# A change to a kernel

A Trainium2 kernel in raw Bass. Each change is traced through the code before it is run; then its result is given, and at the end why.

## The inputs

From the reference program:

~~~python
D_MODEL = 1024
BATCH = 1
SEQ = 512
DEPTH = 2
ROPE_THETA = 10000.0
QBLOCK = 128
NORM_EPS = 1e-6
NEG_INF = -1e30
MLA_HEADS = 8
MLA_Q_LORA = 384
MLA_KV_LORA = 256
MLA_NOPE = 64
MLA_ROPE = 32
MLA_V = 64
SWA_HEADS = 8
SWA_KV_HEADS = 2
SWA_HD = 64
SWA_WINDOW = 128
DIFF_HEADS = 4
DIFF_HD = 64
FOX_HEADS = 8
FOX_HD = 64
FORGET_BIAS_MEAN = 3.0
EVEN_WIDTH = MLA_HEADS * MLA_V + SWA_HEADS * SWA_HD
ODD_WIDTH = DIFF_HEADS * 2 * DIFF_HD + FOX_HEADS * FOX_HD
EVEN_SPLITS = [MLA_Q_LORA, MLA_KV_LORA, MLA_ROPE, SWA_HEADS * SWA_HD,
               SWA_KV_HEADS * SWA_HD, SWA_KV_HEADS * SWA_HD, EVEN_WIDTH]
ODD_SPLITS = [DIFF_HEADS * 2 * DIFF_HD, DIFF_HEADS * 2 * DIFF_HD, DIFF_HEADS * 2 * DIFF_HD,
              FOX_HEADS * FOX_HD, FOX_HEADS * FOX_HD, FOX_HEADS * FOX_HD, FOX_HEADS, ODD_WIDTH]
EVEN_IN = sum(EVEN_SPLITS)
ODD_IN = sum(ODD_SPLITS)
DEPTH_2 = 1
HEAD_DIM = D_MODEL // 16
NSA_HEADS = 6
NSA_KV_GROUPS = 2
CMP_BLOCK = 32
CMP_STRIDE = 16
def setup_inputs(seed=0):
    out = dict(first_inputs(seed))
    for name, value in second_inputs(seed + 1).items():
        if name != "x":
            out[name + "_2"] = value
    return out
def setup_inputs(seed=0):
    import zlib
    import numpy as np
    out = dict(_drawn_inputs(seed))
    spreads = {}
    factors = {'b_ada': 2.783,
     'g_pre': 4.689,
     'g_post': 5.957,
     'ev_q_norm': 8.0,
     'ev_kv_norm': 8.0,
     'ev_sinks': 8.0,
     'od_subln': 8.0,
     'cmp_pos_2': 8.0,
     'w_ck1_2': 4.346,
     'w_ck2_2': 4.326,
     'hg_norm_w_2': 5.814,
     'rel_bias_2': 4.435}
    for name, (base, spread) in spreads.items():
        noise = np.random.default_rng([zlib.crc32(name.encode()), seed]).standard_normal(out[name].shape)
        drawn = base * np.exp(spread * noise) if base else spread * noise
        out[name] = jnp.asarray(drawn.astype(out[name].dtype))
    for name, factor in factors.items():
        out[name] = (out[name] * factor).astype(out[name].dtype)
    return out
~~~

## The kernel

This version passes the check below. Parts that the changes do not touch are left out, as marked.

~~~python
from contextlib import ExitStack
import math
import numpy as np
import concourse.bass as bass
from concourse import mybir
F32 = mybir.dt.float32
ALU = mybir.AluOpType
ACT = mybir.ActivationFunctionType
AX = mybir.AxisListType
P = 128
D = 1024
S = 512
T = S // P
KT = D // P
# ... lines 15 to 17 left out
MN = 64
# ... lines 19 to 23 left out
CB, CS = 32, 16
NC = (S - CB) // CS + 1
SBH, HGH = 4, 6
ALPHA = 2 ** 0.25
LN_EPS = 1e-5
# ... lines 29 to 37 stand in the diff
    n = np.maximum(dist, 0)
    large = 16 + (np.log(np.maximum(n, 1).astype(np.float32) / np.float32(16))
                  / np.float32(math.log(128 / 16)) * np.float32(16)).astype(np.int32)
# ... lines 41 to 44 left out
def constants():
# ... lines 46 to 54 left out
    c["causal"] = np.concatenate([zero, np.where(k <= q, 0, NEG).astype(np.float32)], 1)
    c["strict"] = np.concatenate([zero, np.where(k < q, 0, NEG).astype(np.float32)], 1)
    c["window"] = np.concatenate([np.where(k > q, 0, NEG), np.where(k <= q, 0, NEG)], 1).astype(np.float32)
# ... lines 58 to 64 stand in the diff
    c["levels"] = np.concatenate(lev, 1).astype(np.float32)
    end = np.arange(NC) * CS + CB - 1
    ok = (np.arange(S)[:, None] >= end[None, :]).astype(np.float32)
# ... lines 68 to 70 left out
def finish_tile(L, i):
    return [("mT", L, i, 0), ("mT", L, i, 1), ("y", L, i, 0), ("y", L, i, 1)]
def next_input(L, i):
    return [("hT", L, i, 0), ("hT", L, i, 1)]
EARLY = 5
# ... lines 76 to 114 left out
def filler_schedule(L):
    names = [t for _, tiles in FILLERS[L] for t in tiles]
    counts, done = [], []
    for n, steps in SPREAD[L]:
        mine, names = names[:n], names[n:]
# ... lines 120 to 139 left out
    def transposes(name):
        jobs.extend((name, i) for i in range(T))
# ... lines 142 to 241 left out
            kept["gate", c[2]] = slots[c]
            kept["ada"] = turn % RING
    return slots
# ... lines 245 to 251 stand in the diff
def two_block_kernel(nc, A, C, out):
    jobs, chunks, chunk_end = pr_plan()
    prn = {name: n for n, name in enumerate(jobs)}
    beside = {t for L in range(3) for _, tiles in FILLERS[L] for t in tiles}
    beside |= {("gate0", 0, 0), ("gate1", 0, 0), ("gate1", 0, 1), ("nz", 0)}
    bank_of, nth, per_bank, turn = [], [], [0] * 8, [0, 0]
    for name in jobs:
        few = name in beside or name[0] in ("kbT", "st", "mE", "ye") or name[:2] in (("mT", 2), ("y", 2))
# ... lines 260 to 264 left out
    with ExitStack() as ctx:
# ... lines 266 to 269 left out
        def sem(name):
            return ctx.enter_context(nc.semaphore(name))
        PR = [bank(f"PR{i}") for i in range(2)]
        SCB = ctx.enter_context(nc.psum_tensor("SC", [P, 1024], F32))
        PTB = ctx.enter_context(nc.psum_tensor("PT", [P, 1024], F32))
        SC = [SCB[:, 0:512], SCB[:, 512:1024]]
        PT = [PTB[:, 0:512], PTB[:, 512:1024]]
        GB = [v[:, :].rearrange("p (r n) -> p r n", r=2) for v in (SCB, PTB)]
        OB = [bank(f"OB{i}") for i in range(2)]
# ... lines 279 to 281 left out
        hT = sb("hT", [P, KT, S])
        tok = sb("tok", [P, T, D])
# ... lines 284 to 287 left out
        d1 = sb("d1", [P, 512])
        d2 = sb("d2", [P, 512])
        d3 = sb("d3", [P, 512])
# ... lines 291 to 312 left out
        ss = sb("ss", [P, 8])
        rv = sb("rv", [P, 8])
        rr = sb("rr", [P, 8])
        rt = sb("rt", [P, 8])
        lamr = sb("lamr", [P, 4, 64])
        lam = sb("lam", [P, 8])
# ... lines 319 to 325 left out
        arena = sb("arena", [P, 17984])
# ... lines 327 to 344 left out
        a2 = carve([("nqT", (3, S), P), ("ksT", (S,), P), ("kwT", (S,), P), ("vs", (T, P), P),
                    ("vw", (T, P), P), ("B", (NSH, S), P), ("sbq", (2, S), P), ("sbk", (2, S), P),
                    ("sbv", (T, 256), P), ("hgt", (T * NSH * NC,), P), ("hq", (3, S), P),
                    ("key", (3, S), P), ("b", (3, S), P), ("hi", (T, 384), P),
# ... lines 349 to 351 left out
        kvC = {n: arena[:, o:o + 1024].rearrange("p (g t) -> p g t", g=NG)
               for n, o in (("k", 6656), ("v", 7680))}
        relrow = arena[0:NSH, 16384:17024]
        onehot_r = arena[0:33, 17024:17664]
# ... lines 356 to 372 stand in the diff
        levels = grow[:, 0:GW]
        lng = arena[:, 7680:8704]
        lnb = arena[:, 8704:9728]
# ... lines 376 to 381 left out
        bgate = arena[:, 13440:14464]
# ... lines 383 to 390 left out
        pr_free = [sem(f"pr_free{i}") for i in range(8)]
# ... lines 392 to 399 left out
        hg_in = sem("hg_in")
# ... lines 401 to 406 left out
        act_seq = sem("act_seq")
# ... lines 408 to 412 left out
        sq_s = sem("sq_s")
# ... lines 414 to 427 left out
        mean_s = sem("mean_s")
# ... lines 429 to 444 left out
        y_s = sem("y_s")
        ye_s = sem("ye_s")
        yr_s = sem("yr_s")
# ... lines 448 to 457 stand in the diff
        po_v = sem("po_v")
        po_e = sem("po_e")
        plan = [attention_plan(L) for L in range(3)]
        s_no, v_no, g_no, last_v = {}, {}, {}, {}
        s_units, v_units = [], []
        for L in range(3):
            for g, (kind, i, vus) in enumerate(plan[L]):
                for j, sus in enumerate(vus):
                    v_no[L, g, j] = len(v_units)
# ... lines 467 to 476 left out
        def steps(L):
            mine = [v for v, e in enumerate(v_units) if e[0] == L]
# ... lines 479 to 531 left out
        def take(eng, name):
            p = prn[name]
            eng.wait_ge(pr_done, p + 1)
            return JB[bank_of[p]]
        def drained(eng, name):
            p = prn[name]
            for b in range(8):
                got = [q for q in range(max(0, p - 15), p + 1) if bank_of[q] == b]
                if got:
                    eng.wait_ge(pr_free[b], nth[got[-1]])
        def banks_back(eng, name):
            for b in range(2, 8):
                last = [q for q in range(prn[name] + 1) if bank_of[q] == b][-1]
                eng.wait_ge(pr_free[b], nth[last])
        def freed(eng, name):
            p = prn[name]
            eng.wait_ge(pr_free[bank_of[p]], nth[p])
        def used(eng, name):
            eng.wait_ge(pr_done, prn[name] + 1)
# ... lines 551 to 602 left out
        def _(sp):
            for n, c in enumerate(chunks):
# ... lines 605 to 607 left out
                if c == ("w", "gate0", 0):
                    used(sp, ("ukv", T - 1, 1))
                    sp.dma_start(bgate, rows(A["b_ada"], D, 2 * D)).then_inc(row_in, 16)
                    sp.dma_start(gpost, rows(A["g_post"], D)).then_inc(row_in, 16)
                    drained(sp, ("relrow", 1))
                    sp.dma_start(one, relrow).then_inc(rel_out, 16)
                if c == ("ada", 1, 4):
                    drained(sp, ("adag", 0, 1))
                    sp.dma_start(bgate, rows(A["b_ada"], D, ADA + 2 * D)).then_inc(row_in, 16)
                    sp.dma_start(gpost, rows(A["g_post"], D, D)).then_inc(row_in, 16)
                for where, src in chunk_parts(c)[2]:
# ... lines 619 to 622 left out
                    sp.dma_start(dst, src).then_inc(w_in[slot[c]], 16)
                if c == ("w", "fk"):
                    sp.wait_ge(rel_out, 16)
                    sp.dma_start(scr, bass.AP(one.tensor, one.offset, [[640, NSH], [0, P], [1, 640]])).then_inc(rep_out, 16)
# ... lines 627 to 640 left out
        def _(pe):
            count = [0]
            def begin(name):
# ... lines 644 to 646 left out
                if nth[p] > 1:
                    pe.wait_ge(pr_free[bank_of[p]], nth[p] - 1)
# ... lines 649 to 660 left out
            def feature_major(name, W, c0, m=P):
                b = begin(name)
                contract(b[0:m, :], lambda k: W[:, k, c0:c0 + m], lambda k: hT[:, k, :], KT).then_inc(pr_done, 1)
            def transposes(name, srcs, m=P):
                b = begin(name)
                for j, s in enumerate(srcs):
                    tr = pe.transpose(b[0:m, j * P:j * P + P], s, ident[:, :])
                tr.then_inc(pr_done, 1)
# ... lines 669 to 681 left out
            def tile_matmuls(name):
# ... lines 683 to 700 left out
                if kind == "ye":
# ... lines 702 to 704 left out
                    W = weights(("wo", 2, h))
                    b = begin(name)
                    for k in range(EARLY):
                        mm = pe.matmul(b[:, :], tok[:, i, k * P:k * P + P], W[:, k, :], start=(k == 0), stop=(k == EARLY - 1))
                        if k == EARLY - 1:
                            mm.then_inc(pr_done, 1)
# ... lines 711 to 715 left out
                W = None if kind in ("adac", "adag") else weights(("wo", L, h) if kind == "y" else chunk_of[name])
                b = begin(name)
                if kind == "adac":
# ... lines 719 to 722 left out
                    mm.then_inc(pr_done, 1)
# ... lines 724 to 732 left out
                if kind == "adas":
                    w = P // STRIPS
                    for k in range(KT):
# ... lines 736 to 738 left out
                        if k == KT - 1:
                            mm.then_inc(pr_done, 1)
# ... lines 741 to 743 left out
                for k in range(KT):
# ... lines 745 to 753 left out
                    if k == KT - 1:
                        mm.then_inc(pr_done, 1)
# ... lines 756 to 759 left out
            def make_hT(upto=KT, first=0):
# ... lines 761 to 764 left out
                if upto == KT:
                    drained(pe, ("hT", 0, KT - 1))
            def attention(L):
                def values(v):
# ... lines 769 to 781 left out
                    mm.then_inc(pv_done, 1)
# ... lines 783 to 821 left out
            def output_tile(i):
                b = begin(("mT", 2, i, 0))
                for k in range(EARLY, KT):
                    if k == EARLY:
                        pe.wait_ge(hof, i + 1)
                    tr = pe.transpose(b[:, (k - EARLY) * P:(k - EARLY + 1) * P], tok[:, i, k * P:k * P + P], ident[:, :])
                    if k == KT - 1:
                        tr.then_inc(pr_done, 1)
                    yield
                freed(pe, ("mT", 2, i, 0))
                for h in range(2):
                    W = weights(("wo", 2, h))
                    b = begin(("y", 2, i, h))
                    for k in range(EARLY, KT):
                        mm = pe.matmul(b[:, :], hT[:, k, i * P:i * P + P], W[:, k, :], start=(k == EARLY), stop=(k == KT - 1))
                        if k == KT - 1:
                            mm.then_inc(pr_done, 1)
                        yield
            def last_tile(L):
                pe.wait_ge(ob_free, g_no[L, len(plan[L]) - 1] + 1)
                pe.wait_ge(masked, sum(e[0] <= L for e in s_units))
                for r in range(2):
                    pe.wait_ge(pt_ev[r], (sum(e[0] <= L for e in v_units) + 1 - r) // 2)
# ... lines 845 to 854 left out
            for c in range(4):
                if c == 3:
                    make_hT(upto=HT_FIRST)
                W = weights(("ada", 0, c))
                b = begin(("adas", 0, c))
                w = P // STRIPS
                for k in range(KT):
                    j = k % STRIPS
                    mm = pe.matmul(b[w * j:w * j + w, :], cond[:, k:k + 1].to_broadcast([P, w]), W[:, k, :],
                                   start=(k < STRIPS), stop=(k >= KT - STRIPS))
                mm.then_inc(pr_done, 1)
                freed(pe, ("adas", 0, c))
                b = begin(("adac", 0, c))
                for m in range(4):
                    mm = pe.matmul(b[:, m:m + 1], (d1, d2)[c % 2][:, m * P:m * P + P], pick[:, :],
                                   start=True, stop=True)
                mm.then_inc(pr_done, 1)
            make_hT(first=HT_FIRST)
            W = weights(("w", "cq"))
            for i in range(T):
                token_major(("cq", i), W, i, 0, 384)
            W = weights(("w", "ckv"))
# ... lines 877 to 891 left out
            for w, src, K, n, tr_name, tile in (("uq", a0["cqT"], 3, 384, "mqT", qtok),
                                                ("ukv", a0["ckvT"], 2, 512, "mkT", ktok)):
                W = weights(("w", w))
# ... lines 895 to 903 left out
            def roped(name, n, nt, tile):
                W = weights(("w", name[0]))
# ... lines 906 to 924 left out
            W = weights(("w", "dv"))
# ... lines 926 to 932 left out
            W = weights(("w", "kvc"))
# ... lines 934 to 943 left out
            W = weights(("w", "kw"))
# ... lines 945 to 947 left out
            W = weights(("w", "nq"))
            for m in range(3):
                feature_major(("nq", m), W, m * P)
            for n, name in (("k", "ckh"), ("v", "cvh")):
                W = weights(("w", f"c{n}1"))
# ... lines 953 to 969 left out
            for r in range(2):
                pe.wait_ge(pt_ev[r], (len(v_units) + 1 - r) // 2)
            for c in range(T):
# ... lines 973 to 998 stand in the diff
                    if m == 0:
                        if c >= 2:
                            pe.wait_ge(hof, c - 1)
# ... lines 1002 to 1010 stand in the diff
                                       a2["hi"][:, c, h * MN:h * MN + MN],
                                       start=(c == 0), stop=(c == 0 or r == 1))
                    mm.then_inc(ho_done, 1)
                beside_it = output_tile(c - 1) if c else (None for name in heads_ahead(T - 1) for _ in tile_matmuls(name))
# ... lines 1015 to 1029 left out
                if c < T - 1:
                    drained(pe, ("kbT", c))
                    b = begin(("st", c))
                    for m in range(3):
                        mm = pe.matmul(b[:, m * P:m * P + P], kbT[:, m * P:m * P + P],
                                       a2["hi"][:, c, m * P:m * P + P], start=True, stop=True)
                    mm.then_inc(pr_done, 1)
# ... lines 1037 to 1039 left out
        def _(act):
            seen = Ticks()
            def link(ins):
                n = seen.next("act_seq")
                ins.then_inc(act_seq, 1)
                act.wait_ge(act_seq, n)
            def give(ins, s, value):
                ins.then_inc(s, 1)
                act.wait_ge(s, value)
            def release(ins, name):
                p = prn[name]
                give(ins, pr_free[bank_of[p]], nth[p])
            def hear(s, key):
                act.wait_ge(s, seen.next(key))
            def say(ins, s, key):
                give(ins, s, seen.next(key))
            def copy(dst, src, scale=1.0):
                return act.activation(dst, src, ACT.Copy, scale=scale)
            def rsqrt(n=1):
                hear(rs_v, "rs_v")
                link(act.activation(rr[:, 0:n], rv[:, 0:n], ACT.Ln))
                say(act.activation(rr[:, 0:n], rr[:, 0:n], ACT.Exp, scale=-0.5), rs_e, "rs_e")
# ... lines 1062 to 1075 left out
            def hT_even():
                act.wait_ge(mod_s, 1)
                for k in range(0, KT, 2):
                    b = take(act, ("hT", 0, k))
                    release(act.activation(hT[:, k, :], b[:, :], ACT.Identity, scale=acol[:, k:k + 1],
                                           bias=modc[:, k:k + 1]), ("hT", 0, k))
            def input_half(L, i):
# ... lines 1083 to 1088 left out
                else:
                    for k in range(4):
                        ins = act.activation(hT[:, k, t], b[:, k * P:k * P + P], ACT.Identity, scale=acol[:, k:k + 1],
                                             bias=modc[:, k:k + 1])
# ... lines 1093 to 1155 left out
            def forget_tile(m):
                key, u = a2["key"][:, m, :], a2["b"][:, m, :]
# ... lines 1158 to 1167 left out
            def attention(L):
# ... lines 1169 to 1175 left out
                def close_behind(v):
                    if v >= 1 and v_units[v - 1][0] == L and last_v[L, v_units[v - 1][1]] == v - 1 \
                            and v_units[v - 1][3][0][0] == "dif":
                        rsqrt(DH)
                    for chain in chains:
                        next(chain, None)
                for r_, (v, (_, g, j, sus), new) in enumerate(steps(L)):
                    for s in new:
# ... lines 1184 to 1200 left out
                        give(act.activation(pb[:, s % NP, 0:n], zm[:, s % 2, 0:n], ACT.Exp,
                                            bias=nmax[:, row, c:c + 1], scale=-1.0,
                                            accum_out=rsum[:, row, c:c + 1]), p_done, s + 1)
                        if su[0] == "swa":
                            link(act.activation(esink[:, row, c:c + 1], sink[:, 0, c:c + 1], ACT.Exp,
                                                bias=nmax[:, row, c:c + 1]))
# ... lines 1207 to 1214 left out
                    give(copy(pts[0:r, v % 2, 0:w], PT[v % 2][0:r, 0:w]), pt_ev[v % 2], v // 2 + 1)
                    if r_ < len(schedule[L][1]):
                        for name in schedule[L][1][r_]:
# ... lines 1218 to 1220 left out
                    if L == 2 and r_ in HG_EARLY:
                        exponentials(HG_EARLY.index(r_))
                close_behind(v)
# ... lines 1224 to 1242 stand in the diff
                for chain in chains:
                    for _ in chain:
                        pass
# ... lines 1246 to 1249 left out
                say(act.activation(stage[:, 0:D], tok[:, i, :], ACT.Square, accum_out=ss[:, 0:1]), sq_s, "sq_s")
                rsqrt()
# ... lines 1252 to 1256 left out
            for src in (A["c"], A["b_ada"][0:1, 0:2 * D], A["b_ada"][1:2, 0:2 * D], A["g_pre"],
                        A["ev_q_norm"], A["ev_kv_norm"], A["cmp_pos_2"][0]):
                n = int(np.prod(src.shape)) // P
                act.dma_start(vrows[at:at + n, :], bass.AP(src.tensor, src.offset, [[P, n], [1, P]])).then_inc(v_in, 16)
# ... lines 1261 to 1271 left out
            act.dma_start(lamr[:, :, :], bass.AP(A["od_lambda"].tensor, 0, [[0, P], [64, 4], [1, 64]])).then_inc(c_in, 16)
# ... lines 1273 to 1281 left out
            for name, nk, dst, g in (("cqT", 3, a0["cqT"], qn), ("ckvT", 2, a0["ckvT"], kvn)):
                for i in range(T):
                    b = take(act, (name, i))
                    for k in range(nk):
                        ins = act.activation(dst[:, k, i * P:i * P + P], b[:, k * P:k * P + P], ACT.Copy,
                                             scale=g[:, k:k + 1])
# ... lines 1288 to 1338 left out
            act.dma_start(levels, C["levels"]).then_inc(hg_in, 16)
            act.dma_start(hgnorm, rows(A["hg_norm_w_2"], 384)).then_inc(hg_in, 16)
# ... lines 1341 to 1356 left out
            for m in range(3):
                b = take(act, ("nq", m))
                release(copy(a2["nqT"][:, m, :], b[:, :], MN ** -0.5), ("nq", m))
            for _ in range(2):
                hear(ge_b, "ge_b")
                say(act.activation(d2[:, 0:NG * NC], d2[:, 0:NG * NC], ACT.Exp,
                                   scale=-2.0 * math.sqrt(2.0 / math.pi)), ge_a, "ge_a")
            tile_done(("nz", 0))
            attention(2)
# ... lines 1366 to 1372 stand in the diff
                        used(act, ("st", c - 1))
                    release(copy(kbT, b[:, 0:384]), ("kbT", c))
                if c:
# ... lines 1376 to 1390 stand in the diff
                freed(act, ("y", 2, i, h))
                ins = act.activation(tok[:, i, w], ybuf2[:, i % 2, w], ACT.Copy, accum_out=ss[:, 4 + h:5 + h])
                if h == 0:
                    link(ins)
            say(ins, ln_q, "ln_q")
            hear(ln_m, "ln_m")
            say(act.activation(tok[:, i, :], ybuf2[:, i % 2, :], ACT.Square, bias=lam[:, 7:8], accum_out=ss[:, 4:5]),
                ln_q, "ln_q")
            rsqrt()
        @block.gpsimd
        def _(pool):
            seen = Ticks()
            def own(ins):
                n = seen.next("pool_own")
                ins.then_inc(pool_own, 1)
                pool.wait_ge(pool_own, n)
# ... lines 1407 to 1413 left out
            def tt(dst, a, b, op):
                return pool.tensor_tensor(dst, a, b, op)
            def halves(v, l, off, ref=False):
                h = 1 << l
                dims = [list(d) for d in v.ap]
# ... lines 1419 to 1446 stand in the diff
                if i == 0:
                    pool.wait_ge(ln_in, 32)
                yb = ybuf2[:, i % 2, :]
                own(tt(yb, yb, lng, ALU.mult))
                tt(x[:, i, :], yb, lnb, ALU.add).then_inc(x_s, 1)
                pool.wait_ge(x_s, 2 * T + i + 1)
            nsa = [g for g, e in enumerate(plan[2]) if e[0] != "sb"][-1]
# ... lines 1454 to 1456 left out
            differences(0)
            drained(pool, ("hq", 2))
            operands(0)
# ... lines 1460 to 1472 stand in the diff
            def link(ins):
                n = seen.next("dve_seq")
                ins.then_inc(dve_seq, 1)
                dve.wait_ge(dve_seq, n)
            def give(ins, s, value):
                ins.then_inc(s, 1)
                dve.wait_ge(s, value)
            def release(ins, name):
                p = prn[name]
                give(ins, pr_free[bank_of[p]], nth[p])
            def hear(s, key):
                dve.wait_ge(s, seen.next(key))
            def say(ins, s, key):
                give(ins, s, seen.next(key))
            def tt(dst, a, b, op):
                return dve.tensor_tensor(dst, a, b, op)
            def ts(dst, a, s1, op0, s2=None, op1=None):
                if op1 is None:
                    return dve.tensor_scalar(dst, a, s1, None, op0)
                return dve.tensor_scalar(dst, a, s1, s2, op0, op1)
            def stt(dst, a, s, b, op0, op1):
                return dve.scalar_tensor_tensor(out=dst, in0=a, scalar=s, in1=b, op0=op0, op1=op1)
            def rsqrt(src, n, width, eps):
                say(ts(rv[:, 0:n], src, 1.0 / width, ALU.mult, eps, ALU.add), rs_v, "rs_v")
                newton(n)
# ... lines 1498 to 1503 left out
            def square_sum(i):
                link(dve.tensor_tensor_reduce(out=tok[:, i, :], in0=x[:, i, :], in1=x[:, i, :], scale=1.0,
                                              scalar=0.0, op0=ALU.mult, op1=ALU.add,
                                              accum_out=lam_ss[:, i:i + 1]))
# ... lines 1508 to 1521 left out
            def residual_ahead(i, h):
                b, w = take(dve, ("ye", i, h)), slice(512 * h, 512 * h + 512)
                release(stt(x[:, i, w], x[:, i, w], ALPHA, b[:, :], ALU.mult, ALU.add), ("ye", i, h))
# ... lines 1525 to 1536 left out
            def chain_newton(c):
                hear(po_e, "po_e")
                link(tt(rt[:, c], rr[:, c], rr[:, c], ALU.mult))
                link(tt(rt[:, c], rt[:, c], rv[:, c], ALU.mult))
                link(ts(rt[:, c], rt[:, c], -0.5, ALU.mult, 1.5, ALU.add))
                link(tt(rr[:, c], rr[:, c], rt[:, c], ALU.mult))
            def residual_chain(L, i):
                c, yb = slice(6 + i % 2, 7 + i % 2), tok[:, i, :]
# ... lines 1545 to 1566 left out
            def modulation(L, c):
                b = take(dve, ("adac", L, c))
                if c == 0 and L:
                    drained(dve, ("hT", L - 1, KT - 1))
# ... lines 1571 to 1595 left out
            def sigmoid(name, c0, n):
# ... lines 1597 to 1599 left out
                say(ts(t[:, 0:n], b[:, c0:c0 + n], -SIG_CLAMP, ALU.max), sil_c, "sil_c")
# ... lines 1601 to 1603 left out
                late.append((name, dst, b[:, c0:c0 + n], t[:, 0:n]))
            def finish_gates():
# ... lines 1606 to 1611 stand in the diff
                if kind in ("gate0", "gate1"):
                    silu(name, 0, 512, tok[:, i, 512 * name[1]:512 * name[1] + 512])
# ... lines 1614 to 1667 left out
            def forget_tile(m):
                f, key, u, v = a2["hq"][:, m, :], a2["key"][:, m, :], a2["b"][:, m, :], a2["hgt"][:, 0:S]
# ... lines 1670 to 1690 left out
            def finish_group(L, g, part=0):
# ... lines 1692 to 1694 left out
                ob, row = OB[no % 2], no % 16
# ... lines 1696 to 1741 left out
            def attention(L):
# ... lines 1743 to 1753 left out
                def finish_weights(v, g, sus):
# ... lines 1755 to 1764 left out
                    if sus[-1][0] == "cmp":
                        dve.wait_ge(p_done, s + 1)
                        give(tt(pb[:, s % NP, 0:n], pb[:, s % NP, 0:n], a2["cmpok"][:, plan[L][g][1], 0:n], ALU.mult),
                             post, post_no[v] + 1)
                def close_behind(v):
                    if late_group:
                        finish_group(*late_group.pop(), part=1)
                    if v >= 1 and v_units[v - 1][0] == L and last_v[L, v_units[v - 1][1]] == v - 1:
                        finish_group(L, v_units[v - 1][1])
                    for chain in chains:
                        next(chain, None)
# ... lines 1776 to 1781 stand in the diff
                        row, c = g_no[L, sg] % 16, su[1]
                        if su[0] != "sb":
# ... lines 1784 to 1788 left out
                        if su[0] == "sb":
                            give(tt(z, SC[s % 2][:, 0:n], mask, ALU.add), masked, s + 1)
# ... lines 1791 to 1794 left out
                        give(dve.tensor_tensor_reduce(out=z, in0=SC[s % 2][:, 0:n], in1=mask, scale=-scale,
                                                      scalar=start, op0=ALU.add, op1=ALU.min,
                                                      accum_out=nmax[:, row, c:c + 1]), masked, s + 1)
                    if s_units[-1][0] == L and s_no[sus[-1]] + LOOK >= len(s_units) - 1:
                        stick_tail()
# ... lines 1800 to 1806 stand in the diff
                            tile_done(name)
                close_behind(v)
                finish_group(L, len(plan[L]) - 1)
            def last_tile(L):
                i = T - 1
                yb = tok[:, i, :]
# ... lines 1813 to 1853 left out
            for n in range(2):
                ins = dve.tensor_tensor_reduce(out=lamr[:, 2 * n, :], in0=lamr[:, 2 * n, :], in1=lamr[:, 2 * n + 1, :],
                                               scale=1.0, scalar=0.0, op0=ALU.mult, op1=ALU.add,
                                               accum_out=lam[:, n:n + 1])
# ... lines 1858 to 1934 left out
            def blocks(n):
                for g in range(NG):
                    src = kvC[n][:, g, 0:S]
                    src = bass.AP(src.tensor, src.offset, [list(src.ap[0]), [2, 16], [CS, NC]])
# ... lines 1939 to 1951 left out
            for name, dst in (("ckh", a2["hk"]), ("cvh", a2["hv"])):
# ... lines 1953 to 1961 left out
                release(tt(dst, d1[:, 0:n], d2[:, 0:n], ALU.mult), (name,))
# ... lines 1963 to 1969 left out
            finish_gates()
            attention(2)
# ... lines 1972 to 2044 stand in the diff
            hear(ln_q, "ln_q")
            say(ts(lam[:, 7:8], ss[:, 4:5], ss[:, 5:6], ALU.add, -1.0 / D, ALU.mult), ln_m, "ln_m")
            dve.wait_ge(ln_in, 32)
            link(stt(x[:, i, :], ybuf2[:, i % 2, :], lam[:, 7:8], lng, ALU.add, ALU.mult))
            hear(ln_q, "ln_q")
            rsqrt(ss[:, 4:5], 1, D, LN_EPS)
            for h in range(2):
                w = slice(512 * h, 512 * h + 512)
                give(stt(x[:, i, w], x[:, i, w], rr[:, 0:1], lnb[:, w], ALU.mult, ALU.add), out_s, h + 1)
# ... lines 2054 to 2062 left out
def widen(v, n):
    return bass.AP(v.tensor, v.offset, [list(d) for d in v.ap] + [[0, n]])
# ... lines 2065 to 2092 left out
~~~

## The check

Each version is built for the chip and then run in the instruction-level simulator with its race detector on. The run must end, and the outputs must be finite and agree with the reference within bounds. A version can fail by a data race, a semaphore race, a deadlock, NaN or inf, wrong values, a read of memory that it has not written, or a refusal by the build. The simulator fills memory that was never written with NaN and refuses most reads of bytes that still belong to an earlier tile. The race detector takes semaphore waits and drains, with what follows from them, as order. Queue order serves between TensorE's matmuls and transposes, except in the row-tile case below; on another engine it does not order a compute instruction's write after an earlier compute instruction's read, whatever the distance. It also counts as data races, when nothing orders them, two engines on one PSUM bank and 32-partition quadrant, reads included; two matmuls from different row tiles of one tiling mode into one bank and quadrant; and two Pool instructions in which different Q7 cores both read or both write the same 16 partitions, the cores being counted from each operand's start partition. A wait on an engine's compute instruction covers its earlier compute instructions. Most reads of SBUF or PSUM bytes last written under another tensor's name are refused, padding included.

## Change 1, to the kernel above

~~~diff
--- before.py
+++ after.py
@@ -29,9 +29,9 @@
 LOG_FLOOR = float(np.log(np.float32(1e-30)))
 CLAMP = 80.0
 NLEV = 7
-HB = 64
+HB = 32
 HP = 3
-GW = NLEV * HB
+GW = 6 * HB
 ADA = 3 * D
 def bucket_onehots():
     dist = np.arange(-511, 513)
@@ -58,7 +58,7 @@
     c["ident"] = np.eye(P, dtype=np.float32)
     lev = []
     s, t = np.arange(P)[:, None] % HB, np.arange(HB)[None, :]
-    for l in range(NLEV - 1):
+    for l in range(GW // HB - 1):
         h = 1 << l
         lev.append((s // (2 * h) == t // (2 * h)) & (s % (2 * h) < h) & (t % (2 * h) >= h))
     lev.append(s == t)
@@ -245,7 +245,7 @@
 WCOLS = KT * 512
 SIG_CLAMP = 44.0
 NP = 4
-HG_EARLY = (78, 84)
+HG_EARLY = (75, 82)
 LOOK = 2
 _CONSTS = ["cos_head", "sin_head", "cos_lat", "sin_lat", "causal", "strict", "window", "ident",
            "levels", "cmp_ok", "onehot_r"]
@@ -356,17 +356,19 @@
         tbl = arena[0:33, 17664:17664 + NSH]
         blk = {"k": stage[:, 0:992].rearrange("p (c n) -> p c n", c=16),
                "v": stage[:, 1024:1024 + 992].rearrange("p (c n) -> p c n", c=16)}
-        Y = [arena[:, o:o + NLEV * 384].rearrange("p (l m t) -> p l m t", l=NLEV, m=3)
-             for o in (0, 2688)]
         slot = ring_slots(chunks)
         spare = ring[:, slot["w", "hi"], :]
-        qb = [v.rearrange("p (m t) -> p m t", m=3) for v in (arena[:, 5376:5760], spare[:, 2048:2432])]
-        kb = [v.rearrange("p (m t) -> p m t", m=3) for v in (arena[:, 5760:6144], spare[:, 2432:2816])]
+        YF = [[arena[:, 0:2688]], [arena[:, 2688:5376]],
+              [hT[:, 0:5, :].rearrange("p k s -> p (k s)")[:, 0:2304], d3[:, 0:384]]]
+        Y = [[part[:, 384 * l:384 * l + 384].rearrange("p (m t) -> p m t", m=3)
+              for part in parts for l in range(part.shape[1] // 384)] for parts in YF]
+        qb = [v.rearrange("p (m t) -> p m t", m=3) for v in (arena[:, 5376:5760], spare[:, 2048:2432], spare[:, 3328:3712])]
+        kb = [v.rearrange("p (m t) -> p m t", m=3) for v in (arena[:, 5760:6144], spare[:, 2432:2816], spare[:, 3712:4096])]
         att_all = spare[:, 2816:3328]
         att = [att_all[:, 256 * n:256 * n + 256].rearrange("p (r t) -> p r t", r=2) for n in range(2)]
         ybuf2 = spare[:, 0:2048].rearrange("p (b n) -> p b n", b=2)
         kbT = arena[:, 6144:6528]
-        dec = [arena[:, 6528 + 4 * r:6531 + 4 * r] for r in range(2)]
+        dec = [arena[:, 6528 + 4 * r:6531 + 4 * r] for r in range(3)]
         state = arena[:, 6656:7040].rearrange("p (m e) -> p m e", m=3)
         hgnorm = arena[:, 17600:17984]
         gm = stage[:, 0:2 * GW].rearrange("p (r n) -> p r n", r=2)
@@ -448,10 +450,14 @@
         g_done = sem("g_done")
         gm_s = sem("gm_s")
         gs_s = sem("gs_s")
+        gc_s = sem("gc_s")
         ho_done = sem("ho_done")
         hof = sem("hof")
         st_s = sem("st_s")
         ln_s = sem("ln_s")
+        ln_f = sem("ln_f")
+        ho_sq = sem("ho_sq")
+        att_zero = sem("att_zero")
         ln_q = sem("ln_q")
         ln_m = sem("ln_m")
         out_s = sem("out_s")
@@ -973,26 +979,31 @@
                 t = slice(c * P, c * P + P)
                 pe.wait_ge(yr_s, c + 1)
                 if c < T - 1:
-                    transposes(("kbT", c), [kb[c % 2][:, m, :] for m in range(3)])
+                    transposes(("kbT", c), [kb[c % 3][:, m, :] for m in range(3)])
                 def level_products(m):
                     n = c * HP + m
+                    G, y = GB[n % 2], Y[c % 3]
                     if n >= 2:
-                        pe.wait_ge(gm_s, n - 1)
-                    for l in range(NLEV):
-                        for j in range(2):
-                            u = slice(HB * j, HB * j + HB)
-                            for r in range(2):
-                                q = slice(MN * r, MN * r + MN)
-                                if l < NLEV - 1:
-                                    a = b_ = Y[c % 2][q, l, m, u]
+                        pe.wait_ge(gc_s, n - 1)
+                    halves = [slice(MN * r, MN * r + MN) for r in range(2)]
+                    for l in range(GW // HB):
+                        for b in range(P // HB):
+                            u = slice(HB * b, HB * b + HB)
+                            for r, q in enumerate(halves):
+                                if l < GW // HB - 1:
+                                    k_, q_ = y[l][q, m, u], y[l][q, m, u]
                                 else:
-                                    w = slice(c * P + HB * j, c * P + HB * j + HB)
-                                    a, b_ = a2["key"][q, m, w], a2["hq"][q, m, w]
-                                pe.matmul(GB[n % 2][u, r, HB * l:HB * l + HB], a, b_, start=True, stop=True)
-                    for r in range(2):
-                        q = slice(MN * r, MN * r + MN)
-                        mm = pe.matmul(GB[n % 2][0:HB, r, GW:GW + HB], Y[c % 2][q, NLEV - 1, m, 0:HB],
-                                       Y[c % 2][q, NLEV - 1, m, HB:P], start=True, stop=True)
+                                    w = slice(c * P + HB * b, c * P + HB * b + HB)
+                                    k_, q_ = a2["key"][q, m, w], a2["hq"][q, m, w]
+                                pe.matmul(G[u, r, HB * l:HB * l + HB], k_, q_, start=True, stop=True)
+                    for j in range(2):
+                        for r, q in enumerate(halves):
+                            u = slice(64 * j, 64 * j + HB)
+                            pe.matmul(G[u, r, GW:GW + HB], y[5][q, m, u], y[5][q, m, 64 * j + HB:64 * j + 64],
+                                      start=True, stop=True)
+                    for r, q in enumerate(halves):
+                        mm = pe.matmul(G[0:64, r, GW + HB:GW + HB + 64], y[6][q, m, 0:64], y[6][q, m, 64:P],
+                                       start=True, stop=True)
                     mm.then_inc(g_done, 1)
                 def outputs(m):
                     n = c * HP + m
@@ -1002,9 +1013,10 @@
                         if c > 0:
                             drained(pe, ("st", c - 1))
                     if c > 0:
-                        pe.matmul(OB[c % 2][:, m * P:m * P + P], qb[c % 2][:, m, :], state[:, m, :],
+                        pe.matmul(OB[c % 2][:, m * P:m * P + P], qb[c % 3][:, m, :], state[:, m, :],
                                   start=True, stop=False)
                     pe.wait_ge(gs_s, n + 1)
+                    pe.wait_ge(gc_s, n + 1)
                     for r in range(2):
                         h = 2 * m + r
                         mm = pe.matmul(OB[c % 2][:, h * MN:h * MN + MN], att[n % 2][:, r, :],
@@ -1224,19 +1236,36 @@
             def exponentials(c):
                 t = slice(c * P, c * P + P)
                 act.wait_ge(y_s, c + 1)
-                link(act.activation(Y[c % 2], Y[c % 2], ACT.Exp))
-                link(act.activation(kb[c % 2], kb[c % 2], ACT.Exp))
-                link(act.activation(qb[c % 2], a2["b"][:, :, t], ACT.Exp))
-                if c >= 2:
-                    act.wait_ge(pr_free[bank_of[prn["st", c - 2]]], nth[prn["st", c - 2]])
-                give(act.activation(dec[c % 2], a2["b"][:, :, c * P + P - 1:c * P + P], ACT.Exp), ye_s, c + 1)
-            def output_tile(i):
+                for part in YF[c % 3]:
+                    link(act.activation(part, part, ACT.Exp))
+                link(act.activation(kb[c % 3], kb[c % 3], ACT.Exp))
+                link(act.activation(qb[c % 3], a2["b"][:, :, t], ACT.Exp))
+                if c >= 3:
+                    act.wait_ge(pr_free[bank_of[prn["st", c - 3]]], nth[prn["st", c - 3]])
+                give(act.activation(dec[c % 3], a2["b"][:, :, c * P + P - 1:c * P + P], ACT.Exp), ye_s, c + 1)
+            def cross_blocks(c, m):
+                n = c * HP + m
+                G, w = GB[n % 2], att[n % 2]
+                act.wait_ge(gm_s, n + 1)
+                for j in range(2):
+                    u = slice(64 * j, 64 * j + HB)
+                    link(copy(w[u, :, 64 * j + HB:64 * j + 64], G[u, :, GW:GW + HB]))
+                give(copy(w[0:64, :, 64:P], G[0:64, :, GW + HB:GW + HB + 64]), gc_s, n + 1)
+            def norm_sum(i):
                 drained(act, ("y", 2, i, 1))
+                say(act.activation(tok[:, i, :], ybuf2[:, i % 2, :], ACT.Copy, accum_out=ss[:, 0:1]), sq_s, "sq_s")
+            def norm_square(i):
+                hear(mean_s, "mean_s")
+                say(act.activation(tok[:, i, :], ybuf2[:, i % 2, :], ACT.Square, bias=lam[:, 7:8], accum_out=ss[:, 0:1]),
+                    sq_s, "sq_s")
+            def norm_factor():
+                hear(po_v, "po_v")
+                link(act.activation(rr[:, 7:8], rv[:, 7:8], ACT.Ln))
+                say(act.activation(rr[:, 7:8], rr[:, 7:8], ACT.Exp, scale=-0.5), po_e, "po_e")
+            def norm_scale(i):
+                hear(ln_f, "ln_f")
                 yb = ybuf2[:, i % 2, :]
-                say(act.activation(tok[:, i, :], yb, ACT.Copy, accum_out=ss[:, 0:1]), sq_s, "sq_s")
-                hear(mean_s, "mean_s")
-                say(act.activation(tok[:, i, :], yb, ACT.Square, bias=lam[:, 7:8], accum_out=ss[:, 0:1]), sq_s, "sq_s")
-                rsqrt()
+                give(act.activation(yb, yb, ACT.Identity, scale=rr[:, 7:8], bias=lam[:, 7:8]), ln_s, i + 1)
             def last_tile(L):
                 i = T - 1
                 mixed_half(L, i)
@@ -1366,7 +1395,9 @@
             act.wait_ge(ob_free, g_no[2, len(plan[2]) - 1] + 1)
             act.dma_start(lng, rows(A["ln_g_2"], D)).then_inc(ln_in, 16)
             act.dma_start(lnb, rows(A["ln_b_2"], D)).then_inc(ln_in, 16)
-            for c in range(T + 1):
+            exponentials(2)
+            act.wait_ge(att_zero, 1)
+            for c in range(T):
                 if c < T - 1:
                     b = take(act, ("kbT", c))
                     if c:
@@ -1376,15 +1407,32 @@
                     b = take(act, ("mT", 2, c - 1, 0))
                     release(copy(hT[:, EARLY:KT, (c - 1) * P:c * P],
                                  b[:, 0:384].rearrange("p (j t) -> p j t", j=KT - EARLY)), ("mT", 2, c - 1, 0))
-                else:
+                cross_blocks(c, 0)
+                if c >= 2:
+                    norm_sum(c - 2)
+                cross_blocks(c, 1)
+                if c == 0:
                     for g in range(2):
                         mixed_ahead(T - 1, g)
-                if 1 <= c < T - 1:
-                    exponentials(c + 1)
                 if c >= 2:
-                    output_tile(c - 2)
-                if c < T:
-                    rsqrt(HGH)
+                    norm_square(c - 2)
+                if c == 2:
+                    exponentials(3)
+                cross_blocks(c, 2)
+                if c >= 2:
+                    norm_factor()
+                act.wait_ge(ho_done, HP * (c + 1))
+                give(act.activation(d2[:, 0:384], OB[c % 2][:, 0:384], ACT.Square), ho_sq, c + 1)
+                rsqrt(HGH)
+                if c >= 2:
+                    norm_scale(c - 2)
+            b = take(act, ("mT", 2, T - 1, 0))
+            release(copy(hT[:, EARLY:KT, (T - 1) * P:T * P],
+                         b[:, 0:384].rearrange("p (j t) -> p j t", j=KT - EARLY)), ("mT", 2, T - 1, 0))
+            norm_sum(T - 2)
+            norm_square(T - 2)
+            norm_factor()
+            norm_scale(T - 2)
             i = T - 1
             for h in range(2):
                 w = slice(512 * h, 512 * h + 512)
@@ -1419,28 +1467,28 @@
                 return bass.AP(v.tensor, v.offset + off, [dims[0], dims[1], [2 * h, P // (2 * h)], [0 if ref else 1, h]])
             def differences(c):
                 bc = a2["b"][:, :, c * P:c * P + P]
-                if c >= 2:
-                    pool.wait_ge(g_done, HP * (c - 1))
-                    pool.wait_ge(ho_done, HP * (c - 1))
+                if c >= 3:
+                    pool.wait_ge(g_done, HP * (c - 2))
+                    pool.wait_ge(ho_done, HP * (c - 2))
                 for l in range(NLEV):
                     h = 1 << l
-                    yl = Y[c % 2][:, l, :, :]
+                    yl = Y[c % 3][l]
                     ref = halves(bc, l, h - 1, True)
                     own(tt(halves(yl, l, 0), ref, halves(bc, l, 0), ALU.subtract))
                     own(tt(halves(yl, l, h), halves(bc, l, h), ref, ALU.subtract))
                 last = a2["b"][:, :, c * P + P - 1]
-                tt(kb[c % 2], widen(last, P), bc, ALU.subtract).then_inc(y_s, 1)
+                tt(kb[c % 3], widen(last, P), bc, ALU.subtract).then_inc(y_s, 1)
                 pool.wait_ge(y_s, c + 1)
             def operands(c):
                 t = slice(c * P, c * P + P)
                 pool.wait_ge(ye_s, c + 1)
                 for l in range(NLEV):
                     h = 1 << l
-                    yl = Y[c % 2][:, l, :, :]
+                    yl = Y[c % 3][l]
                     own(tt(halves(yl, l, 0), halves(yl, l, 0), halves(a2["key"][:, :, t], l, 0), ALU.mult))
                     own(tt(halves(yl, l, h), halves(yl, l, h), halves(a2["hq"][:, :, t], l, h), ALU.mult))
-                own(tt(kb[c % 2], kb[c % 2], a2["key"][:, :, t], ALU.mult))
-                tt(qb[c % 2], qb[c % 2], a2["hq"][:, :, t], ALU.mult).then_inc(yr_s, 1)
+                own(tt(kb[c % 3], kb[c % 3], a2["key"][:, :, t], ALU.mult))
+                tt(qb[c % 3], qb[c % 3], a2["hq"][:, :, t], ALU.mult).then_inc(yr_s, 1)
                 pool.wait_ge(yr_s, c + 1)
             def output_tile(i):
                 pool.wait_ge(ln_s, i + 1)
@@ -1460,13 +1508,11 @@
             used(pool, ("hi", T - 1))
             differences(1)
             operands(1)
-            for c in range(T + 1):
-                if c + 2 < T:
-                    differences(c + 2)
-                if c + 2 < T:
-                    operands(c + 2)
-                if 1 <= c < T:
-                    output_tile(c - 1)
+            for c in range(2, T):
+                differences(c)
+                operands(c)
+            for i in range(T - 1):
+                output_tile(i)
         @block.vector
         def _(dve):
             seen = Ticks()
@@ -1606,6 +1652,9 @@
                 for name, dst, z, t in late:
                     hear(sil_s, "sil_s")
                     release(tt(dst, z, t, ALU.mult), name)
+                    if name[0] == "hz":
+                        dve.wait_ge(hg_in, 32)
+                        link(tt(dst, dst, hgnorm, ALU.mult))
                 late.clear()
             def tile_done(name):
                 kind, i = name[0], name[-1]
@@ -1776,6 +1825,9 @@
                 for r_, (v, (_, g, j, sus), new) in enumerate(steps(L)):
                     if r_:
                         finish_weights(v, g, sus)
+                    stick_end = r_ > 1 and v_units[v - 2][3][0][0] == "sb"
+                    if stick_end:
+                        close_behind(v - 1)
                     for s in new:
                         _, sg, su, _ = s_units[s]
                         _, _, mask, scale, n = score_operands(su)
@@ -1800,7 +1852,7 @@
                     if r_ == 0:
                         finish_weights(v, g, sus)
                     finish_gates()
-                    if r_:
+                    if r_ and not stick_end:
                         close_behind(v - 1)
                     if r_ < len(schedule[L][1]):
                         for name in schedule[L][1][r_]:
@@ -1972,73 +2024,79 @@
             dve.wait_ge(hg_in, 32)
             link(dve.memset(state, 0.0))
             used(dve, ("hi", T - 1))
-            link(dve.memset(att_all.rearrange("p (n t) -> p n t", n=4)[HB:P, :, 0:HB], 0.0))
-            def output_tile(i):
-                yb = ybuf2[:, i % 2, :]
+            give(dve.memset(att_all, 0.0), att_zero, 1)
+            def norm_mean():
                 hear(sq_s, "sq_s")
                 say(ts(lam[:, 7:8], ss[:, 0:1], -1.0 / D, ALU.mult), mean_s, "mean_s")
+            def norm_variance():
                 hear(sq_s, "sq_s")
-                rsqrt(ss[:, 0:1], 1, D, LN_EPS)
-                give(ts(yb, yb, lam[:, 7:8], ALU.add, rr[:, 0:1], ALU.mult), ln_s, i + 1)
+                say(ts(rv[:, 7:8], ss[:, 0:1], 1.0 / D, ALU.mult, LN_EPS, ALU.add), po_v, "po_v")
+            def norm_factor():
+                chain_newton(slice(7, 8))
+                say(tt(lam[:, 7:8], lam[:, 7:8], rr[:, 7:8], ALU.mult), ln_f, "ln_f")
             def residual_half(i, h):
                 w = slice(512 * h, 512 * h + 512)
                 if i >= 2 and h == 0:
                     dve.wait_ge(x_s, 2 * T + i - 1)
                 b = take(dve, ("y", 2, i, h))
                 release(tt(ybuf2[:, i % 2, w], x[:, i, w], b[:, :], ALU.add), ("y", 2, i, h))
+            def level_sums(n):
+                G, w = GB[n % 2], att[n % 2]
+                dve.wait_ge(g_done, n + 1)
+                if n >= 2:
+                    dve.wait_ge(ho_done, n - 1)
+                give(tt(gm, G[:, :, 0:GW], bass.AP(levels.tensor, levels.offset, [list(levels.ap[0]), [0, 2], [1, GW]]),
+                        ALU.mult), gm_s, n + 1)
+                link(tt(gm[:, :, 0:3 * HB], gm[:, :, 0:3 * HB], gm[:, :, 3 * HB:6 * HB], ALU.add))
+                link(tt(gm[:, :, 0:HB], gm[:, :, 0:HB], gm[:, :, HB:2 * HB], ALU.add))
+                for b in range(P // HB):
+                    u = slice(HB * b, HB * b + HB)
+                    ins = tt(w[u, :, u], gm[u, :, 0:HB], gm[u, :, 2 * HB:3 * HB], ALU.add)
+                    if b < P // HB - 1:
+                        link(ins)
+                give(ins, gs_s, n + 1)
+            residual_ahead(2, 1)
             for c in range(T):
-                for m in range(HP):
-                    n = c * HP + m
-                    G, w = GB[n % 2], att[n % 2]
-                    dve.wait_ge(g_done, n + 1)
-                    if n >= 2:
-                        dve.wait_ge(ho_done, n - 1)
-                    link(tt(gm, G[:, :, 0:GW], bass.AP(levels.tensor, levels.offset, [list(levels.ap[0]), [0, 2], [1, GW]]),
-                            ALU.mult))
-                    give(dve.tensor_copy(w[0:HB, :, HB:P], G[0:HB, :, GW:GW + HB]), gm_s, n + 1)
-                    link(tt(gm[:, :, 0:3 * HB], gm[:, :, 0:3 * HB], gm[:, :, 3 * HB:6 * HB], ALU.add))
-                    link(tt(gm[:, :, 0:HB], gm[:, :, 0:HB], gm[:, :, HB:2 * HB], ALU.add))
-                    link(tt(gm[:, :, 2 * HB:3 * HB], gm[:, :, 2 * HB:3 * HB], gm[:, :, 6 * HB:7 * HB], ALU.add))
-                    link(tt(w[0:HB, :, 0:HB], gm[0:HB, :, 0:HB], gm[0:HB, :, 2 * HB:3 * HB], ALU.add))
-                    give(tt(w[HB:P, :, HB:P], gm[HB:P, :, 0:HB], gm[HB:P, :, 2 * HB:3 * HB], ALU.add), gs_s, n + 1)
-                    if c == 0 and m == 0:
-                        residual_ahead(2, 1)
+                level_sums(c * HP)
                 if c >= 2:
-                    output_tile(c - 2)
+                    norm_mean()
+                level_sums(c * HP + 1)
+                if c >= 2:
+                    norm_variance()
+                level_sums(c * HP + 2)
+                if c >= 2:
+                    norm_factor()
                 if c:
                     residual_half(c - 1, 0)
                 else:
                     for h in range(2):
                         residual_ahead(T - 1, h)
-                dve.wait_ge(ho_done, HP * (c + 1))
                 ob = OB[c % 2]
-                link(dve.tensor_copy(d1[:, 0:384], ob[:, 0:384]))
-                link(tt(d2[:, 0:384], d1[:, 0:384], d1[:, 0:384], ALU.mult))
+                o = d1[:, 0:384].rearrange("p (h d) -> p h d", h=HGH)
+                dve.wait_ge(ho_sq, c + 1)
                 link(dve.tensor_reduce(fr[:, 0:HGH], d2[:, 0:384].rearrange("p (h d) -> p h d", h=HGH), AX.X, ALU.add))
                 rsqrt(fr[:, 0:HGH], HGH, MN, EPS)
-                o = d1[:, 0:384].rearrange("p (h d) -> p h d", h=HGH)
-                link(tt(o, o, widen(rr[:, 0:HGH], MN), ALU.mult))
-                link(tt(d1[:, 0:384], d1[:, 0:384], hgnorm, ALU.mult))
+                link(tt(o, ob[:, 0:384].rearrange("p (h d) -> p h d", h=HGH), widen(rr[:, 0:HGH], MN), ALU.mult))
                 dst = tok[:, c, 640:1024]
                 give(tt(dst, dst, d1[:, 0:384], ALU.mult), hof, c + 1)
                 if c:
                     residual_half(c - 1, 1)
                 if c < T - 1:
-                    b = take(dve, ("st", c))
-                    for m in range(3):
-                        for r in range(2):
-                            q = slice(MN * r, MN * r + MN)
-                            src = b[q, m * P + MN * r:m * P + MN * r + MN]
-                            dst = state[q, m, MN * r:MN * r + MN]
-                            if c == 0:
-                                ins = dve.tensor_copy(dst, src)
-                            else:
-                                ins = stt(dst, dst, dec[c % 2][q, m:m + 1], src,
-                                          ALU.mult, ALU.add)
-                            if (m, r) != (2, 1):
-                                link(ins)
+                    b = take(dve, ("st", c))[:, 0:384].rearrange("p (m e) -> p m e", m=3)
+                    for r in range(2):
+                        q = slice(MN * r, MN * r + MN)
+                        mine = state[q, :, q]
+                        if c == 0:
+                            ins = dve.tensor_copy(mine, b[q, :, q])
+                        else:
+                            link(tt(mine, mine, widen(dec[c % 3][q, 0:3], MN), ALU.mult))
+                            ins = tt(mine, mine, b[q, :, q], ALU.add)
+                        if r == 0:
+                            link(ins)
                     release(ins, ("st", c))
-            output_tile(T - 2)
+            norm_mean()
+            norm_variance()
+            norm_factor()
             residual_half(T - 1, 0)
             residual_half(T - 1, 1)
             i = T - 1
~~~

### Trace

1. The hunks in order.
 - `HB` 64→32, `GW = 6 * HB` = 192. Five masked levels plus the diagonal.
 - `HG_EARLY` (78, 84)→(75, 82).
 - A third operand set: `YF[2]` in `hT[:, 0:5]` and `d3`, third `qb`/`kb` in `spare`, third `dec`.
 - New semaphores `gc_s`, `ln_f`, `ho_sq`, `att_zero`.
 - PE: 32-wide blocks, two 32-wide cross blocks, one 64-wide cross block, indices `c % 3`, waits on `gc_s`.
 - ACT: `exponentials`, `cross_blocks`, split norm functions, new chunk loop.
 - Pool: `c % 3`, waits from `c >= 3`, a reordered tail.
 - DVE: `hgnorm` folded into `finish_gates`, `stick_end`, memset of all `att_all`, `level_sums`, the norm split, a state update batched over m.

2. Do sizes and layout fit? `YF[2]` has 2304 of the 2560 columns of `hT[:, 0:5]`, which is 6·384, plus `d3[:, 0:384]`, giving seven levels. `spare` ends at 4096 = `WCOLS`. `dec[2]` is columns 6536:6539, between `kbT` (ending 6528) and `state` (6656). `G` needs 192+32+64 = 288 of 512 columns. All fit.

3. Is the algebra right? Levels 0 to 4 (h = 1..16) live inside 32-blocks; the mask loop gives `GW // HB - 1` = 5 levels, then `s == t`. `level_sums` adds blocks 3..5 to 0..2, then 1 to 0, then 2: six blocks, each once. Level 5 takes keys 64j..64j+32 against queries 64j+32..64j+64, and `cross_blocks` puts them in `w[u, :, 64j+32:64j+64]`. Level 6 takes 0:64 against 64:128. The rest of `att` stays zero from `dve.memset(att_all, 0.0)`. The triangle is complete.

4. Could the two row tiles (partitions 0:64 and 64:128) meet in a bank? `GB` splits 1024 columns as `(r n)`, so `r` selects a bank, and row tile `r` writes only bank `r`. Output starts are 0, 32, 64, 96, the positions that the Trainium skill's TensorE page gives. Every partition of `G[:, :, 0:GW]` is written by `b` = 0..3 before it is read.

5. Do ACT and DVE read `G` together? The skill's PSUM page counts read against read as a collision on a bank and quadrant. DVE's only read of `G` is the `tt(gm, G..., levels)` that gives `gm_s`; ACT does `act.wait_ge(gm_s, n + 1)` before its copies. PE rewrites at n+2 after `gc_s` ≥ n+1. For n=2 it waits for 1, for n=11 it waits for 10. The `att` slot is protected too: DVE waits `ho_done` ≥ n-1 before `gm_s`, so ACT inherits it, and `outputs` waits both `gs_s` and `gc_s`.

6. Does the third set race? `differences(2)` has no wait of its own, but Pool is past `used(pool, ("hi", T - 1))`, so the `hi` weights in `spare` and PE reads of `hT` up to that job are finished. Later transposes use `hT[:, EARLY:KT]`, slices 5 to 7, and the early product reads `tok`. Whether a later filler reads `hT[:, 0:5]` or uses `d3` as scratch is in left-out lines. `differences(3)` reuses set 0 after `g_done` ≥ 3 and `ho_done` ≥ 3, which covers chunk 0; `dec[0]` is rewritten after the release of `st` 0. The first read of each set follows `yr_s`.

7. Does the chunk loop jam? At c=0 ACT takes `kbT`, then `cross_blocks(0,0)` needs `gm_s` 1; DVE first does `residual_ahead(2, 1)`. `mixed_ahead` follows `cross_blocks(0,1)`, which needs `level_products(1)`, which has no wait because n<2. At c=2 ACT takes `mT` 1 before `cross_blocks(2,0)`; its transposes need `hof` 2, given at c=1. `level_products(0)` and `(1)` need `gc_s` 5 and 6, both from chunk 1. `outputs(0)` needs 7, which follows the `mT` copy. The interleaving of `beside_it` is left out; the printed waits make no cycle if the three transposes precede `outputs(0)`.

8. Is the norm handshake balanced? At c=2: `norm_sum(0)` → `norm_mean` → `norm_square` → `norm_variance` → ACT `norm_factor` → DVE `norm_factor` → `norm_scale(0)`. DVE issues each after the matching `level_sums`, with `po_v`/`po_e` counted by the same keys on both sides. Column 7 of `rr`, `rv`, `rt` is outside `rsqrt(HGH)`, which uses 0:6. `lam[:, 7:8]` is next overwritten only after the next `sq_s`, which follows `norm_scale`. Scale rr and bias -mean·rr give the right result.

9. Does the reordered Pool tail starve anyone? At c=3 `residual_half(2, 0)` waits `x_s` 2T+1, from `output_tile(0)`. Pool reaches that after `operands(3)`, which needs `ye_s` 4 from `exponentials(3)` at c=2; `ln_s` 1 comes at the end of c=2. After the loop, `residual_half(3, 0)` waits 2T+2, from `output_tile(1)`, with `ln_s` 2 given at c=3. Tile 2 follows `norm_scale(T - 2)`. No cycle.

10. Is the output norm ordered? ACT waits `ho_done` ≥ 3(c+1), squares OB into `d2`, gives `ho_sq`; DVE then reads `d2` and later OB. ACT overwrites `d2` next chunk, after hearing `rs_v`, which follows the reduction. PE reuses the bank after `hof`. The DVE product has one PSUM input, which is legal.

11. The state update uses `widen(dec[c % 3][q, 0:3], MN)`, shape 64×3×64, on the same partitions as `mine`; the multiply is linked before the add, and r=0 before r=1. The `hgnorm` product waits `hg_in` ≥ 32 before its read, and ACT issues both loads before `attention(2)`.

12. Does `stick_end` or `HG_EARLY` hang attention? `close_behind(v-1)` still runs once per step, only before the new scores, and closes unit v-2, whose product should already be issued. Steps 75 and 82 need Pool's first two `differences`; the step counts are left out, so only this remains open.

13. The printed orderings close. The riskiest new access is Pool writing `hT[:, 0:5]` and `d3` during attention, closed for PE reads by `used(pool, ("hi", T - 1))`; the remaining exposure is a race on `d3`, or a hang through the earlier exponentials. The forecast is that it passes.

Verdict before the run: it passes the check (chance of passing: 68 in 100).

### Result

The version passed the check. It also gave the right result on a Trainium2 chip.

## Why change 1 passed

A near version failed with a data race:

~~~text
PsumBankConflict: PSUM bank conflict (core 0): Activation READ(SC) and the earlier DVE READ(SC) both use PSUM bank 2, partitions 0-31, and nothing orders them: the earlier instruction is DVE instruction #1247 and engine Activation is only synchronized with DVE instructions through #1245.
Prior Instruction I-11301 : DVE TensorTensor wait:S[g_done]>=1 out=[dt.float32@stage_set:[[3072, 128], [1, 384]]] in=[dt.float32@SC_set:[[1024, 128], [512, 2], [1, 192]], dt.float32@grow_set:[[1024, 128], [0, 2], [1, 192]]] op=AluOpType.mult  update:S[gm_s]++1
[cut]
~~~

From that version to this one:

~~~diff
--- before.py
+++ after.py
@@ -985,5 +985,4 @@
                     G, y = GB[n % 2], Y[c % 3]
                     if n >= 2:
-                        pe.wait_ge(gm_s, n - 1)
                         pe.wait_ge(gc_s, n - 1)
                     halves = [slice(MN * r, MN * r + MN) for r in range(2)]
@@ -1248,7 +1247,5 @@
                 n = c * HP + m
                 G, w = GB[n % 2], att[n % 2]
-                act.wait_ge(g_done, n + 1)
-                if n >= 2:
-                    act.wait_ge(ho_done, n - 1)
+                act.wait_ge(gm_s, n + 1)
                 for j in range(2):
                     u = slice(64 * j, 64 * j + HB)
~~~

The change moves the cross-block copies out of score bank pair `G` from DVE to ACT. Before, DVE did both reads of `G`, so one queue held them apart. Now two engines read the same banks, and disjoint columns do not help: the PSUM skill page counts read against read on one bank and quadrant as a collision.

What keeps it right is `act.wait_ge(gm_s, n + 1)` in `cross_blocks`. DVE raises `gm_s` on the `tt(gm, G[:, :, 0:GW], ...)` itself, its only read of `G`, so ACT starts after that read has completed.

The near version had ACT wait on `g_done` and `ho_done` instead. Those order ACT after PE's writes and the earlier use of the `att` slot, but not after DVE's product. The message names DVE #1247, a product of two 192-column halves that waits `S[g_done]>=1` and updates `gm_s`, so n = 0. The Activation instruction is cut; it is likely the first copy, `G[0:32, :, 192:224]`, which fits partitions 0-31.

Dropping `pe.wait_ge(gm_s, n - 1)` is sound: `gc_s` follows ACT's wait on `gm_s`, so PE's remaining wait covers both readers. The `ho_done` wait lost on ACT also comes through DVE, which waits `ho_done` ≥ n-1 before that product.

The trace in hindsight. The forecast was right. Step 5 decided it: it asked whether ACT and DVE read `G` together and closed the question with `gm_s`, the very wait the near version lacked; it also showed that `gc_s` guards PE's rewrite. One sentence of step 6 is too broad: only PE's first read of each set follows `yr_s`, since `exponentials` reads the set after `y_s` and `operands` after `ye_s`; these reads are ordered too, so the forecast does not suffer. Step 13 ranked the Pool writes to `hT[:, 0:5]` and `d3` as the riskiest new access, ahead of this bank. Steps 6, 7 and 12 rested on left-out lines: later users of `d3`, the interleaving of `beside_it`, and the attention step counts behind `HG_EARLY`. The pass settles these doubts for this version in the simulator, and the chip gave the right result.

To carry over. When a second engine takes over part of the reads of a PSUM bank, check that one of the two engines is ordered after the other's read of that bank and quadrant, by its own wait or by what follows from other waits and drains, not only after the matmul that filled it, even where the columns are disjoint.
